# A change to a kernel

A Trainium2 kernel in raw Bass. Each change is traced through the code before it is run; then its result is given, and at the end why.

## The inputs

From the reference program:

~~~python
D_MODEL = 1024
BATCH = 1
SEQ = 256
DEPTH = 2
M_HEADS = 4
M_HEAD_DIM = 128
M_WIDTH = M_HEADS * M_HEAD_DIM
M_CHUNK = 128
CONV_WIDTH = 4
A_HEADS = 8
A_HEAD_DIM = 64
A_WIDTH = A_HEADS * A_HEAD_DIM
MOBA_BLOCK = 256
MOBA_TOPK = 3
Q_CHUNK = 16
REL_BUCKETS = 32
REL_MAX_DIST = 1024
D_FF_DENSE = 2816
N_EXPERTS = 8
TOP_K = 2
D_FF_EXPERT = 3584
N_DENSE = (DEPTH + 1) // 2
N_MOE = DEPTH // 2
EPS = 1e-6
IN_SIZES = (M_WIDTH, M_WIDTH, M_WIDTH, M_WIDTH, M_HEADS, M_HEADS, A_WIDTH, A_WIDTH, A_WIDTH, D_MODEL, D_MODEL)
IN_WIDTH = sum(IN_SIZES)
kernel_name = 'hybrid_mlstm_moba_moe_block'
_drawn_inputs = setup_inputs
def setup_inputs(seed: int = 0) -> dict:
    key = jax.random.key(seed)
    ks = jax.random.split(key, 24)
    f32 = jnp.float32
    def w(k, shape, fan_in):
        return jax.random.normal(k, shape, f32) * (fan_in ** -0.5)
    def gain(k, shape):
        return 1.0 + 0.05 * jax.random.normal(k, shape, f32)
    return {
        'x': jax.random.normal(ks[0], (BATCH, SEQ, D_MODEL), f32),
        'rel_bias': 0.1 * jax.random.normal(ks[1], (REL_BUCKETS, A_HEADS), f32),
        'mix_norm_g': gain(ks[2], (DEPTH, D_MODEL)),
        'w_in': w(ks[3], (DEPTH, D_MODEL, IN_WIDTH), D_MODEL),
        'conv_w': w(ks[4], (DEPTH, CONV_WIDTH, 2 * M_WIDTH), CONV_WIDTH),
        'conv_b': 0.02 * jax.random.normal(ks[5], (DEPTH, 2 * M_WIDTH), f32),
        'igate_b': 0.1 * jax.random.normal(ks[6], (DEPTH, M_HEADS), f32),
        'fgate_b': 3.0 + 3.0 * jax.random.uniform(ks[7], (DEPTH, M_HEADS), f32),
        'mlstm_norm_g': gain(ks[8], (DEPTH, M_WIDTH)),
        'q_norm_g': gain(ks[9], (DEPTH, A_HEAD_DIM)),
        'k_norm_g': gain(ks[10], (DEPTH, A_HEAD_DIM)),
        'w_branch_a': w(ks[11], (DEPTH, M_WIDTH, D_MODEL), M_WIDTH),
        'w_branch_b': w(ks[12], (DEPTH, A_WIDTH, D_MODEL), A_WIDTH),
        'w_out': w(ks[13], (DEPTH, D_MODEL, D_MODEL), D_MODEL),
        'ffn_norm_g': gain(ks[14], (DEPTH, D_MODEL)),
        'dense_w_gate': w(ks[15], (N_DENSE, D_MODEL, D_FF_DENSE), D_MODEL),
        'dense_w_up': w(ks[16], (N_DENSE, D_MODEL, D_FF_DENSE), D_MODEL),
        'dense_w_down': w(ks[17], (N_DENSE, D_FF_DENSE, D_MODEL), D_FF_DENSE),
        'router_w': w(ks[18], (N_MOE, D_MODEL, N_EXPERTS), D_MODEL),
        'expert_w_gate': w(ks[19], (N_MOE, N_EXPERTS, D_MODEL, D_FF_EXPERT), D_MODEL),
        'expert_w_up': w(ks[20], (N_MOE, N_EXPERTS, D_MODEL, D_FF_EXPERT), D_MODEL),
        'expert_w_down': w(ks[21], (N_MOE, N_EXPERTS, D_FF_EXPERT, D_MODEL), D_FF_EXPERT),
    }
def setup_inputs(seed=0):
    import zlib
    import numpy as np
    out = dict(_drawn_inputs(seed))
    spreads = {}
    factors = {'igate_b': 64.0, 'q_norm_g': 4.535, 'k_norm_g': 3.655}
    for name, (base, spread) in spreads.items():
        noise = np.random.default_rng([zlib.crc32(name.encode()), seed]).standard_normal(out[name].shape)
        drawn = base * np.exp(spread * noise) if base else spread * noise
        out[name] = jnp.asarray(drawn.astype(out[name].dtype))
    for name, factor in factors.items():
        out[name] = (out[name] * factor).astype(out[name].dtype)
    return out
~~~

## The kernel

This version passes the check below. Parts that the changes do not touch are left out, as marked.

~~~python
from contextlib import ExitStack
import concourse.bass as bass
from concourse import mybir
F32 = mybir.dt.float32
F32R = mybir.dt.float32r
I32 = mybir.dt.int32
ALU = mybir.AluOpType
ACT = mybir.ActivationFunctionType
AX = mybir.AxisListType.X
P = 128
D = 1024
KT = D // P
S = 256
A = S // P
# ... lines 15 to 27 left out
AHEAD = 4
COLS = 512
MIX = 60
# ... lines 31 to 47 left out
R_MIXG, R_FFNG, R_CONVW, R_CONVB, R_MNG, R_QG, R_KG = 0, 16, 32, 96, 112, 120, 122
NVEC = 124
BT = 384
def ffn_order(widths):
    order, at = [], 0
# ... lines 53 to 62 left out
def program(nc, x_in, rel_bias, mix_norm_g, w_in, conv_w, conv_b, igate_b, fgate_b, mlstm_norm_g,
# ... lines 64 to 66 left out
    with ExitStack() as ctx:
        def sb(name, shape, dt=F32):
            return ctx.enter_context(nc.sbuf_tensor(name, shape, dt))
        def sem(name):
            return ctx.enter_context(nc.semaphore(name))
# ... lines 72 to 76 left out
        hT_hi = sb("hT_hi", [P, KT, S], F32R)
        hT_lo = sb("hT_lo", [P, KT, S], F32R)
# ... lines 79 to 89 left out
        pick = sb("pick", [P, A, P], F32R)
        table = sb("table", [P, A, 3, JOBS])
        cur = sb("cur", [P, A, 4])
        from_row = sb("from_row", [P, 1], I32)
# ... lines 94 to 102 left out
        def mb(name, shape, dt=F32):
            return mix.enter_context(nc.sbuf_tensor(name, shape, dt))
# ... lines 105 to 114 left out
        def fb(name, shape, dt=F32):
            return ffn.enter_context(nc.sbuf_tensor(name, shape, dt))
# ... lines 117 to 122 left out
        def eb(name, shape, dt=F32):
            return moe.enter_context(nc.sbuf_tensor(name, shape, dt))
# ... lines 125 to 153 left out
        ob = v
# ... lines 155 to 157 left out
        pB = ctx.enter_context(nc.psum_tensor("pB", [P, 4, 512], F32))
# ... lines 159 to 171 left out
        B4, B5, B6, B7 = [pB[:, i, :] for i in range(4)]
# ... lines 173 to 219 left out
        def turns(order):
            at = {}
# ... lines 222 to 231 left out
        def _(sp):
# ... lines 233 to 236 left out
            rows = [(R_FFNG, ffn_norm_g.rearrange("l (k p) -> (l k) p", p=P)),
# ... lines 238 to 247 left out
            def load(u, src, shape):
                if u >= RAW:
                    sp.wait_ge(s["w_lo_done"], 2 * (u - RAW) + 2)
                dst = unit_slot(u).rearrange("p (k n) -> p k n", k=shape)
                sp.dma_start(dst, src).then_inc(w_loaded[u % RAW], 16)
            def k_major(w, u, c0, cols):
                wv = w.rearrange("(k p) n -> p k n", p=P)
                kn = UNIT // cols
                for i in range(w.shape[0] // P // kn):
                    load(u + i, wv[:, kn * i:kn * (i + 1), c0:c0 + cols], kn)
            def first_chunk():
                wv = w_in[0].rearrange("(k p) n -> p k n", p=P)
                for q, landed in enumerate((s["first_landed"], w_loaded[0])):
                    sp.dma_start(raw_slot(q).rearrange("p (k n) -> p k n", k=2),
                                 wv[:, 2 * q:2 * q + 2, Q0:Q0 + COLS]).then_inc(landed, 16)
                load(1, wv[:, 4:8, Q0:Q0 + COLS], 4)
            def n_major(w, u, k0, kn):
                wv = w.rearrange("(k p) n -> p k n", p=P)
                for i in range(kn // 2):
                    load(u + i, wv[:, k0 + 2 * i:k0 + 2 * i + 2, :], 2)
            def halved(w, u, k0):
                wv = w.rearrange("(k p) (h n) -> p h k n", p=P, h=2)
                sp.wait_ge(s["w_lo_done"], 2 * (u - RAW) + 2)
                sp.dma_start(unit_slot(u).rearrange("p (h k n) -> p h k n", h=2, k=2),
                             wv[:, :, k0:k0 + 2, :]).then_inc(w_loaded[u % RAW], 16)
            def dense():
                for kind, c, at, n in dense_order:
# ... lines 275 to 279 left out
                    else:
                        k_major((dense_gate if kind == "gate" else dense_up)[0], u, COLS * c, DENSE_W[c])
            def expert(e, j, first=False):
                gate, up, down = [w[0][bass.ds(e, 1)].rearrange("e (k p) n -> p (e k) n", p=P)
                                  for w in (expert_gate, expert_up, expert_down)]
                for kind, c, at, n in expert_order:
                    for q in range(n):
                        r = at + q
                        if kind == "down":
                            src = down[:, 4 * c + q:4 * c + q + 1, :]
                        else:
                            src = (gate if kind == "gate" else up)[:, 2 * q:2 * q + 2, COLS * c:COLS * (c + 1)]
                        if first and r < 2 * RAW:
                            sp.wait_ge(s["w_lo_done"], EX0 + r - 2 * RAW + 1)
                        elif first and r < RING:
# ... lines 295 to 300 left out
            for layer in range(NL):
                for i, c0 in enumerate(CHUNK_COLS):
# ... lines 303 to 306 left out
                    k_major(w_in[layer], (M0[layer] + 4 * i) // 2, c0, COLS)
                u = (M0[layer] + 4 * NCH) // 2
                for half in range(2):
# ... lines 310 to 317 stand in the diff
            with sp.Fori(1, NE) as e:
                expert(e, e)
# ... lines 320 to 330 left out
        def _(g):
# ... lines 332 to 358 left out
            for n in range(2 * A):
                g.dma_start(result_rows[P * n:P * (n + 1), :].rearrange("p (b c) -> p b c", c=P),
                            zeros[:].unsqueeze(1).broadcast_to([P, D // P, P])).then_inc(s["zeros_stored"], 16)
# ... lines 362 to 366 left out
            def move_rows(j):
                g.wait_ge(s["from_ready"], j + 1)
# ... lines 369 to 373 left out
                g.wait_ge(s["slot_ready"], j + 1)
# ... lines 375 to 393 left out
        tok, tok_spare, slot_spare = ids[:, 0:A], ids[:, 2:2 + A], ids[:, 4:5]
# ... lines 395 to 408 left out
        def _(pe):
            mm = nc.tensor.matmul
            def piece(m, work, j=0, between=None):
                pe.wait_ge(s["w_lo_done"], piece_count(m, j))
                hi, lo = w_hi[:, m % PARTS, :], w_lo[:, m % PARTS, :]
                for g, (o, (lh, ll), cols, first, swap) in enumerate(work):
                    if between and g == between[0]:
                        between[1]()
                    for n, (l, r) in enumerate(((lh, hi), (lh, lo), (ll, hi))):
                        r = r[:, cols[0]:cols[1]]
                        ins = mm(o, r if swap else l, l if swap else r, start=first and n == 0, stop=True,
                                 skip_group_check=True)
# ... lines 421 to 423 left out
            def chunk_piece(m, q, cols, banks, hi, lo, tiles, j=0, between=None):
                kn = PIECE // cols
                piece(m, [(banks[a][:, 0:cols], left(hi, lo, kn * q + i, a), (cols * i, cols * (i + 1)),
                           q == 0 and i == 0, False) for i in range(kn) for a in range(tiles)], j, between)
# ... lines 428 to 430 left out
            def turn(o, src, first=True):
                return mm(o, src, ident, is_transpose=True, start=first, stop=True, skip_group_check=True)
# ... lines 433 to 439 left out
            mm(B3[:, R_MIXG:R_FFNG], vec_rows[R_MIXG:R_FFNG, :], ident[R_MIXG:R_FFNG, R_MIXG:R_FFNG],
               is_transpose=True, start=True, stop=True, skip_group_check=True).then_inc(s["vec_psum"], 1)
# ... lines 442 to 458 left out
            def narrow(q, wq):
                pe.wait_ge(s["wg_lo_done"], wq)
                for k in range(KT):
                    pe.wait_ge(s["hT_lo_done"], 4 * q + k // 2 + 1)
                    mm(B2[0:16, 0:S], wg[:, k, :], hT_hi[:, k, :], start=(k == 0), stop=True, skip_group_check=True)
                    ins = mm(B2[0:8, 0:S], wg_hi[:, k, :], hT_lo[:, k, :], start=False, stop=True,
                             skip_group_check=True)
# ... lines 466 to 472 left out
            def halves(p4, half):
                return [p4[:, 2 * (1 - half) + a, :] for a in range(A)]
            def mixer(layer):
# ... lines 476 to 479 left out
                def chunks(a, b):
                    for t in range(a, b):
                        i, q = t // 4, t % 4
                        banks = [pA[:, 2 * (i % 2) + n, :] for n in range(2)]
                        if t < 4:
                            pe.wait_ge(s["hT_lo_done"], 8 * layer + t + 1)
                        if q == 0 and i >= 2:
                            pe.wait_ge(s["lin_evac"], NCH * layer + i - 1)
                        if t == 4:
                            pe.wait_ge(s["gate_pre"], layer + 1)
                        if i < 2:
                            piece(m0 + t, [(banks[f // 2][:, S * (f % 2):S * (f % 2 + 1)],
                                            (hT_hi[:, 2 * q + k, :], hT_lo[:, 2 * q + k, :]),
                                            (COLS * k + P * f, COLS * k + P * (f + 1)),
                                            q == 0 and k == 0 and f % 2 == 0, True)
                                           for k in range(2) for f in range(4)])
                        else:
                            chunk_piece(m0 + t, q, COLS, banks, hT_hi, hT_lo, A)
                at = 1 if layer else 3
# ... lines 499 to 507 left out
                if layer == 0:
                    pe.wait_ge(s["in_vec"], 16 * 4)
                    pe.wait_ge(s["in_qk"], 16 * 4)
                    turn(B4[:, 0:P], vec_rows).then_inc(s["vec_psum"], 1)
                    pe.wait_ge(s["in_cst"], 16)
                    pe.wait_ge(s["in_bias"], 16 * 7)
                    mm(B6[0:AH, 0:BT], rb_sb, hot_sb, start=True, stop=True).then_inc(s["brow_psum"], 1)
                pe.wait_ge(s["lf_ready"], layer + 1)
                mm(B5[:, 0:8], block_of(TRIU), LF, start=True, stop=True).then_inc(s["cum_psum"], 1)
# ... lines 517 to 527 left out
                mm(B7[:, 0:8], block_of(LAST), ST0, start=True, stop=True).then_inc(s["mulast_psum"], 1)
                chunks(9, 19)
                pe.wait_ge(s["qk_ready"], layer + 1)
                for a in range(A):
                    for h in range(MH):
                        tok = slice(P * a, P * (a + 1))
# ... lines 534 to 547 left out
                for h in range(MH):
                    mm(B6[:, P * h:P * (h + 1)], kw[:, h, :], v[:, 0, MD * h:MD * (h + 1)], start=(h == 0), stop=True,
                       skip_group_check=True)
# ... lines 551 to 585 left out
                def logits(pair):
                    if pair == 0:
                        pe.wait_ge(s["qaT_ready"], 2 * layer + 2)
                    else:
                        pe.wait_ge(s["L_ready"], AH * layer + 2 * pair)
                    for i in range(2):
                        lanes = slice(AD * i, AD * (i + 1))
                        mm(pB[:, i, 0:P], qaT[lanes, pair, 0:P], kaT[lanes, pair, 0:P], start=True, stop=True,
                           skip_group_check=True)
                    for i in range(2):
                        lanes = slice(AD * i, AD * (i + 1))
                        mm(pB[:, i, P:P + S], qaT[lanes, pair, P:S], kaT[lanes, pair, :], start=False, stop=True,
                           skip_group_check=True).then_inc(s["lg_psum"], 1)
                def turn_probs(h):
# ... lines 600 to 603 left out
                    for b in range(3):
                        ins = turn(B6[:, P * b:P * (b + 1)], L[h % 2][:, P * b:P * (b + 1)], b == 0)
                    ins.then_inc(s["PT_psum"], 1)
                def weigh(h):
                    n = AH * layer + h
                    pe.wait_ge(s["PT_ready"], n + 1)
                    if h == 4:
                        pe.wait_ge(s["o_evac"], 2 * layer + 1)
                    pt = PT[h % 2]
                    o = bank_as(B7, A, 4, AD)
                    vh = slice(AD * h, AD * (h + 1))
                    mm(o[:, 0, h % 4, :], pt[:, 0:P], av[:, 0, vh], start=(h % 4 == 0), stop=True, skip_group_check=True)
                    mm(o[:, 1, h % 4, :], pt[:, P:2 * P], av[:, 0, vh], start=False, stop=True, skip_group_check=True)
# ... lines 617 to 642 stand in the diff
                    for b in range(2):
                        for i in range(2):
                            for a in range(A):
                                k = 4 * half + 2 * b + i
                                ins = turn(pA[:, 2 * half + b, S * i + P * a:S * i + P * (a + 1)],
                                           ga[:, a, P * k:P * (k + 1)], i == 0 and a == 0)
                        ins.then_inc(s["yT_psum"], 1)
# ... lines 650 to 669 stand in the diff
            ta = turns(dense_order)
            for kind, c, at, n in dense_order:
                if kind == "gate" and c:
# ... lines 673 to 678 left out
                for q in range(n):
                    m = DN0 + at + q
                    if kind == "down" and c == len(DENSE_W) - 1:
                        piece(m, [(halves(pB, q)[a], left(aT_hi[:, c % 2], aT_lo[:, c % 2], i, a),
                                   (COLS * i, COLS * (i + 1)), False, False) for i in range(2) for a in range(A)])
                    elif kind == "down":
                        row_piece(m, q, c == 0 and q == 0, [[halves(pB, h)[a] for h in range(2)] for a in range(A)],
                                  aT_hi[:, c % 2], aT_lo[:, c % 2], A)
                    else:
                        if kind == "gate" and c == 0:
                            pe.wait_ge(s["hT_lo_done"], 4 + q + 1)
                        banks = [pA[:, (0 if kind == "gate" else 2) + a, :] for a in range(A)]
                        chunk_piece(m, q, DENSE_W[c], banks, hT_hi, hT_lo, A)
                    for cc, pos in ta.items():
                        if pos == at + q:
                            pe.wait_ge(s["act_done"], cc + 1)
                            for b in range(2):
                                for i in range(2 if DENSE_W[cc] == COLS else 1):
                                    for a in range(A):
                                        k = (2 * b + i) if DENSE_W[cc] == COLS else b
# ... lines 699 to 712 left out
            for a in range(A):
                ins = mm(B5[:, 16:24], block_of(ONES), sel[:, a, :], start=False, stop=True, skip_group_check=True)
# ... lines 715 to 719 left out
            def gather(j):
                pe.wait_ge(s["pick_ready"], j + 1)
                for b in range(2):
                    o = bank_as(pB[:, 1 + b, :], 4, P)
                    for i in range(4):
                        k = 4 * b + i
                        for n, (a, src) in enumerate(((0, g_hi), (1, g_hi), (0, g_lo), (1, g_lo))):
                            ins = mm(o[:, i, :], src[:, a, P * k:P * (k + 1)], pick[:, a, :],
                                     start=(i == 0 and n == 0), stop=True, skip_group_check=True)
                    ins.then_inc(s["gather_psum"], 1)
            def gather_rows(j):
                pe.wait_ge(s["rows_gathered"], 16 * j)
                for b in range(2):
                    for i in range(4):
                        k = 4 * b + i
                        ins = turn(pB[:, 1 + b, P * i:P * (i + 1)], xg_rows[:, P * k:P * (k + 1)], i == 0)
                    ins.then_inc(s["gather_psum"], 1)
            def last_piece(m, q, half, j):
                pe.wait_ge(s["w_lo_done"], piece_count(m, j))
                c = (NCX - 1) % 2
                cols = slice(512 * half, 512 * (half + 1))
                for l, r in ((ex_hi, w_hi), (ex_hi, w_lo), (ex_lo, w_hi)):
# ... lines 742 to 762 stand in the diff
                for a in range(A):
                    o = pA[:, a, :] if half else pB[:, 1 + a, :]
                    for n, src in enumerate((hT_hi, hT_lo)):
                        ins = mm(bank_as(o, 4, P), spread[:, a, :], y_half(src, half), start=(n == 0), stop=(n == 1))
                    ins.then_inc(s["scatter_psum"], 1)
            def job(j, first=False, last=False):
                for kind, c, at, n in expert_order:
                    if kind == "gate":
# ... lines 771 to 773 left out
                    if kind == "down":
                        pe.wait_ge(s["aT_lo_done"], T0 + NCX * j + c + 1)
                        if c == 0 and not first:
                            pe.wait_ge(s["y_rows_done"], 2 * j)
                    if last and c == NCX - 1 and kind == "down":
                        for half in range(2):
                            for q in range(n):
                                last_piece(EX0 + at + q, q, half, j)
                        continue
                    for q in range(n):
                        m = EX0 + at + q
                        if kind == "gate" and c == 0 and q % 2 == 0:
# ... lines 786 to 788 left out
                        else:
                            chunk_piece(m, q, COLS, [B0 if kind == "gate" else B1], hT_hi, hT_lo, 1, j=j)
                        for cc, pos in te.items():
                            if pos == at + q:
                                pe.wait_ge(s["act_done"], D0 + NCX * j + cc + 1)
                                pe.wait_ge(s["aT_lo_done"], T0 + NCX * j + cc)
# ... lines 795 to 802 stand in the diff
                            gather_rows(j + 1)
                if last:
# ... lines 805 to 808 left out
            job(0, first=True)
# ... lines 810 to 812 left out
            job(middle + 1, last=True)
        @block.scalar
        def _(eng):
# ... lines 816 to 822 left out
            cap = [EX0 + FFE + AHEAD]
            def split_to(m_end, j=0):
                while nxt[0] < min(m_end, cap[0]):
                    m = nxt[0]
                    wait_loaded(eng, m, j)
                    if m >= PARTS:
                        eng.wait_ge(s["w_used"], piece_count(m - PARTS, j))
                    f(w_hi[:, m % PARTS, :], raw_slot(m),
                      ACT.Copy).then_inc(s["w_hi_done"], 1)
                    nxt[0] += 1
            def after(m, j=0):
                split_to(m + 1 + AHEAD, j)
                eng.wait_ge(s["w_used"], piece_count(m, j))
# ... lines 836 to 874 left out
            def mixer(layer):
# ... lines 876 to 909 left out
                for a in range(A):
                    eng.wait_ge(s["sT_psum"], A * layer + a + 1)
                    f(sT[:, a], bank_as(pB[:, a, :], MH, P), ACT.Copy).then_inc(s["sT_ready"], 1)
# ... lines 913 to 916 left out
                f(caug[:, :, MD], B7[:, 0:MH], ACT.Copy).then_inc(s["c_ready"], 1)
# ... lines 918 to 932 left out
                split_to(m0 + 29 + AHEAD)
                def gate(i):
                    after(m0 + 4 * i + 3)
                    i2 = i - 7
                    dst = ga if i2 < 2 else gb
                    f(dst[:, :, 512 * (i2 % 2):512 * (i2 % 2 + 1)], pA[:, 2 * (i % 2):2 * (i % 2) + 2, :],
                      ACT.Sigmoid).then_inc(s["lin_evac"], 1)
                for b in range(2):
                    eng.wait_ge(s["haT_psum"], 2 * layer + b + 1)
                    for i in range(2):
                        h = 2 * b + i
                        ins = f(haT_hi[:, h, :], pB[:, 2 + b, S * i:S * (i + 1)], ACT.Copy,
                                scale=col(R_MNG + MH * layer + h))
                    ins.then_inc(s["haT_hi_done"], 1)
                gate(7)
                split_to(m0 + 32 + AHEAD)
                for w, (dst, row) in enumerate(((qaT, R_QG), (kaT, R_KG))):
                    eng.wait_ge(s["qaT_psum"], 2 * layer + w + 1)
                    f(dst, pB[:, 2 * w:2 * w + 2, :].rearrange("p b (t c) -> p (b t) c", t=2), ACT.Copy,
                      scale=col(row + layer)).then_inc(s["qaT_ready"], 1)
                split_to(m0 + 35 + AHEAD)
                for h in range(AH):
# ... lines 955 to 957 left out
                        ins = f(L[h % 2][:, c0:c1], L[h % 2][:, c0:c1], ACT.Exp, bias=MX[:, 2 * h + t:2 * h + t + 1],
                                accum_out=SUMS[:, 2 * h + t:2 * h + t + 1])
# ... lines 960 to 984 stand in the diff
            eng.wait_ge(s["vec_zero"], 1)
            eng.dma_start(vec_rows[R_MIXG:R_FFNG, :], mix_norm_g.rearrange("l (k p) -> (l k) p", p=P))\
# ... lines 987 to 993 left out
            for t in range(FFD):
                for c, w in enumerate(DENSE_W):
                    if t == en["gate", c]:
                        after(DN0 + t)
# ... lines 998 to 1000 left out
                    if t == ta[c]:
                        after(DN0 + t)
                        for b in range(2):
                            eng.wait_ge(s["aT_psum"], 2 * c + b + 1)
                            k = w // COLS + 1
                            f(aT_hi[:, c % 2, k * b:k * (b + 1), :], bank_as(pA[:, 2 + b, :], k, S),
                              ACT.Copy).then_inc(s["aT_hi_done"], 1)
            split_to(DN0 + FFD + AHEAD)
            for half in range(2):
                after(DN0 + FFD - 2 + half)
# ... lines 1011 to 1023 left out
            def gathered(j):
                for b in range(2):
                    eng.wait_ge(s["gather_psum"], 2 * j + b + 1)
                    for i in range(4):
                        k = 4 * b + i
                        ins = f(hT_hi[:, k, 0:P], pB[:, 1 + b, P * i:P * (i + 1)], ACT.Copy,
                                scale=col(R_FFNG + KT + k))
                    ins.then_inc(s["xg_hi_done"], 1)
            def output_hi():
                for half in range(2):
                    eng.wait_ge(s["half_used"], 4 * half + 4)
                    f(y_half(hT_hi, half), bank_as(pA[:, 2 + half, :], 4, P), ACT.Copy,
                      scale=gslot).then_inc(s["y_hi_done"], 1)
            def output_rows(j, first):
                eng.wait_ge(s["slot_ready"], j + 1)
                if not first:
# ... lines 1040 to 1043 left out
            def job(j, first=False, last=False):
                if last:
                    cap[0] = EX0 + FFE
                for t in range(FFE):
                    for c in range(NCX):
                        if t == ee["gate", c]:
                            after(EX0 + t, j)
                            eng.wait_ge(s["act_done"], D0 + NCX * j + c)
                            f(ex_sg[:], B0, ACT.Silu).then_inc(s["silu_done"], 1)
                        if t == te[c]:
                            after(EX0 + t, j)
                            eng.wait_ge(s["aT_psum"], T0 + NCX * j + c + 1)
                            f(ex_hi[:, c % 2], bank_as(B4, 4, P), ACT.Copy).then_inc(s["aT_hi_done"], 1)
# ... lines 1057 to 1063 stand in the diff
                        after(EX0 + t, j)
                        gathered(j + 1)
                if not last:
                    after(EX0 + FFE - 1, j)
                    nxt[0] -= FFE
                    output_rows(j, first)
# ... lines 1070 to 1074 left out
            job(0, first=True)
# ... lines 1076 to 1078 left out
            job(middle + 1, last=True)
        @block.vector
        def _(eng):
# ... lines 1082 to 1088 left out
            cap = [EX0 + FFE + AHEAD]
            def split_to(m_end, j=0):
                while nxt[0] < min(m_end, cap[0]):
                    m = nxt[0]
                    eng.wait_ge(s["w_hi_done"], piece_count(m, j))
                    tt(w_lo[:, m % PARTS, :], raw_slot(m),
                       w_hi[:, m % PARTS, :].bitcast(F32), ALU.subtract).then_inc(s["w_lo_done"], 1)
                    nxt[0] += 1
            def after(m, j=0):
                split_to(m + 1 + AHEAD, j)
                eng.wait_ge(s["w_used"], piece_count(m, j))
# ... lines 1100 to 1120 left out
            def mixer(layer):
# ... lines 1122 to 1197 left out
                for a in range(A):
# ... lines 1199 to 1217 left out
                    if a == 0:
                        link(ins)
                        split_to(m0 + 26 + AHEAD)
                ins.then_inc(s["cell_ss"], 1)
                split_to(m0 + 27 + AHEAD)
# ... lines 1223 to 1225 left out
                tt(sov, sov, CRMS.unsqueeze(2).broadcast_to([P, A * MH, MD]), ALU.mult).then_inc(s["ha_ready"], 1)
# ... lines 1227 to 1229 left out
                split_to(m0 + 29 + AHEAD)
                for b in range(2):
                    eng.wait_ge(s["haT_hi_done"], 2 * layer + b + 1)
                    for i in range(2):
                        h = 2 * b + i
                        ins = stt(haT_lo[:, h, :], pB[:, 2 + b, S * i:S * (i + 1)], col(R_MNG + MH * layer + h),
# ... lines 1236 to 1238 left out
                link(nc.vector.reciprocal(QRMS, QRMS))
                qkh = aqk[:].rearrange("p w a (h d) -> p (w a h) d", h=AH)
                tt(qkh, qkh, QRMS.unsqueeze(2).broadcast_to([P, 4 * AH, AD]), ALU.mult).then_inc(s["qkn_ready"], 1)
# ... lines 1242 to 1248 stand in the diff
                    o, l = pB[:, h % 2, :], L[h % 2]
                    if n == 0:
                        eng.wait_ge(s["toep_loaded"], 16)
# ... lines 1252 to 1254 left out
                    nc.vector.tensor_reduce(MX[:, 2 * h:2 * h + 1], l[:, 0:P], AX, ALU.max)
                    link(nc.vector.tensor_reduce(MX[:, 2 * h + 1:2 * h + 2], l[:, P:P + S], AX, ALU.max))
                    ts(MX[:, 2 * h:2 * h + 2], MX[:, 2 * h:2 * h + 2], -1.0, None, ALU.mult).then_inc(s["L_ready"], 1)
# ... lines 1258 to 1264 stand in the diff
                        o4 = bank_as(B7, A, 4, AD)
                        for a in range(A):
                            r = sums.rearrange("p (h a) -> p a h", a=A)[:, a, :].unsqueeze(2).broadcast_to([P, 4, AD])
# ... lines 1268 to 1274 stand in the diff
                       obT_hi[:, 2 * b:2 * b + 2, :].bitcast(F32), ALU.subtract).then_inc(s["obT_lo_done"], 1)
                eng.wait_ge(s["lin_evac"], NCH * (layer + 1))
                def part(t, a, half):
                    return t[:, a, 512 * half:512 * (half + 1)]
                for half in range(2):
                    after(m0 + 45 + 2 * half)
                    for a in range(A):
                        ins = tt(part(ga, a, half), halves(pA, half)[a], part(ga, a, half), ALU.mult)
                link(ins)
                after(m0 + 49)
                for a in range(A):
                    link(tt(part(gb, a, 0), halves(pB, 0)[a], part(gb, a, 0), ALU.mult))
                    ins = tt(part(ga, a, 0), part(ga, a, 0), part(gb, a, 0), ALU.add)
                ins.then_inc(s["y_ready"], 1)
                for b in range(4):
                    if b == 2:
                        eng.wait_ge(s["w_used"], piece_count(m0 + 51, 0))
                        for a in range(A):
# ... lines 1293 to 1305 stand in the diff
            def add_banks(half):
                for a in range(A):
                    y = x[:, a, 512 * half:512 * (half + 1)]
                    tt(y, halves(pB, half)[a], y, ALU.add).then_inc(s["x_ready"], 1)
# ... lines 1310 to 1316 left out
            for t in range(FFD):
                for c, w in enumerate(DENSE_W):
                    if t == en["up", c]:
                        after(DN0 + t)
# ... lines 1321 to 1326 left out
                    if t == ta[c]:
                        after(DN0 + t)
                        for b in range(2):
                            k = w // COLS + 1
# ... lines 1331 to 1394 left out
            def choose(j):
                hj = sm(104, JOBS)
                prod = sm(120, 3 * A * JOBS).rearrange("p (a e) -> p a e", e=JOBS)
                hw = hj.unsqueeze(1).broadcast_to([P, 3 * A, JOBS])
# ... lines 1399 to 1406 left out
                lk(nc.vector.tensor_reduce(cur[:, :, 0:3], prod.rearrange("p (a i) e -> p a i e", a=A), AX, ALU.add))
                assert ch[0] == CHOOSE
                for a in range(A):
                    ins = ts(pick[:, a, :], cst[:, IOTA, :], cur[:, a, 0:1], None, ALU.is_equal)
                ins.then_inc(s["pick_ready"], 1)
            def choose_first():
                for a in range(A):
# ... lines 1414 to 1419 stand in the diff
            NCX, D0 = len(EXPERT_W), len(DENSE_W)
            T0 = 2 * D0
            def gathered(j):
                for b in range(2):
                    eng.wait_ge(s["xg_hi_done"], 2 * j + b + 1)
                    for i in range(4):
                        k = 4 * b + i
                        ins = stt(hT_lo[:, k, 0:P], pB[:, 1 + b, P * i:P * (i + 1)], col(R_FFNG + KT + k),
                                  hT_hi[:, k, 0:P].bitcast(F32), ALU.mult, ALU.subtract)
                    ins.then_inc(s["xg_lo_done"], 1)
            def output_lo():
                for half in range(2):
                    eng.wait_ge(s["y_hi_done"], half + 1)
                    stt(y_half(hT_lo, half), bank_as(pA[:, 2 + half, :], 4, P), gslot,
                        y_half(hT_hi, half).bitcast(F32), ALU.mult, ALU.subtract).then_inc(s["y_lo_done"], 1)
            def add_half(half):
                for a in range(A):
                    eng.wait_ge(s["scatter_psum"], 2 * half + a + 1)
                    y = x[:, a, 512 * half:512 * (half + 1)]
                    tt(y, pA[:, a, :] if half else pB[:, 1 + a, :], y, ALU.add).then_inc(s["added"], 1)
# ... lines 1440 to 1442 left out
            def job(j, first=False, last=False):
                if last:
                    cap[0] = EX0 + FFE
                for t in range(FFE):
                    for c in range(NCX):
                        if t == ee["up", c]:
                            after(EX0 + t, j)
# ... lines 1450 to 1452 left out
                        if t == te[c]:
                            after(EX0 + t, j)
                            eng.wait_ge(s["aT_hi_done"], T0 + NCX * j + c + 1)
                            tt(ex_lo[:, c % 2], bank_as(B4, 4, P), ex_hi[:, c % 2].bitcast(F32),
# ... lines 1457 to 1475 stand in the diff
                    if t == 75 and not last:
                        after(EX0 + t, j)
                        gathered(j + 1)
                if not last:
                    after(EX0 + FFE - 1, j)
# ... lines 1481 to 1483 left out
                if last:
# ... lines 1485 to 1488 left out
            split_to(EX0 + AHEAD)
            gathered(0)
            job(0, first=True)
# ... lines 1492 to 1494 left out
            job(middle + 1, last=True)
# ... lines 1496 to 1539 left out
~~~

## The check

Each version is built for the chip and then run in the instruction-level simulator with its race detector on. The run must end, and the outputs must be finite and agree with the reference within bounds. A version can fail by a data race, a semaphore race, a deadlock, NaN or inf, wrong values, a read of memory that it has not written, or a refusal by the build. The simulator fills memory that was never written with NaN and refuses most reads of bytes that still belong to an earlier tile.

## Change 1, to the kernel above

~~~diff
--- before.py
+++ after.py
@@ -310,8 +310,10 @@
                     k_major(w_branch_a[layer], u + half, COLS * half, COLS)
                 for half in range(2):
                     k_major(w_branch_b[layer], u + 2 + half, COLS * half, COLS)
-                for half in range(2):
-                    k_major(w_out[layer], u + 4 + 2 * half, COLS * half, COLS)
+                wv = w_out[layer].rearrange("(k p) n -> p k n", p=P)
+                for i in range(2):
+                    for half in range(2):
+                        load(u + 4 + 2 * i + half, wv[:, 4 * i:4 * i + 4, COLS * half:COLS * (half + 1)], 4)
                 if layer == 0:
                     dense()
             expert(0, 0, first=True)
@@ -617,26 +619,26 @@
                     mm(o[:, 1, h % 4, :], pt[:, 2 * P:3 * P], av[:, 1, vh], start=False, stop=True,
                        skip_group_check=True).then_inc(s["o_psum"], 1)
                 logits(0)
-                chunks(34, 35)
+                chunks(34, 36)
                 for pair in range(AH // 2):
                     h = 2 * pair
                     turn_probs(h)
-                    chunks(35 + h, 36 + h)
+                    chunks(36 + h, 37 + h)
                     turn_probs(h + 1)
                     if pair + 1 < AH // 2:
                         logits(pair + 1)
                     weigh(h)
-                    chunks(36 + h, 37 + h)
+                    chunks(37 + h, 38 + h)
                     weigh(h + 1)
-                chunks(43, 44)
-                pe.wait_ge(s["o_evac"], 2 * layer + 2)
-                for b in range(2):
-                    for i in range(2):
-                        for a in range(A):
-                            t = 2 * b + i
-                            ins = turn(pB[:, b, S * i + P * a:S * i + P * (a + 1)], ob[:, a, P * t:P * (t + 1)],
-                                       i == 0 and a == 0)
-                    ins.then_inc(s["obT_psum"], 1)
+                def turn_ob():
+                    pe.wait_ge(s["o_evac"], 2 * layer + 2)
+                    for b in range(2):
+                        for i in range(2):
+                            for a in range(A):
+                                n = 2 * b + i
+                                ins = turn(pB[:, b, S * i + P * a:S * i + P * (a + 1)], ob[:, a, P * n:P * (n + 1)],
+                                           i == 0 and a == 0)
+                        ins.then_inc(s["obT_psum"], 1)
                 t = 44
                 def turn_y(half):
                     pe.wait_ge(s["y_ready"], 2 * layer + half + 1)
@@ -650,20 +652,22 @@
                 for n, (hi, lo, p4, done) in enumerate(((haT_hi, haT_lo, pA, "haT_lo_done"),
                                                         (obT_hi, obT_lo, pB, "obT_lo_done"))):
                     pe.wait_ge(s[done], 2 * layer + 2)
+                    turn_between = {(0, 0, 1): (2, turn_ob), (1, 1, 1): (2, lambda: turn_y(0))}
                     for half in range(2):
                         if n == 0:
                             pe.wait_ge(s["lin_evac"], NCH * layer + NCH - 1 + half)
                         for q in range(2):
                             chunk_piece(m0 + t, q, COLS, halves(p4, half), hi, lo, A,
-                                        between=(2, lambda: turn_y(0)) if (n, half, q) == (1, 1, 1) else None)
+                                        between=turn_between.get((n, half, q)))
                             t += 1
-                for half in range(2):
-                    for q in range(4):
-                        if half == 0:
-                            pe.wait_ge(s["h_parts"], 4 * layer + q + 1)
-                        chunk_piece(m0 + t, q, COLS, halves(pB, half), hT_hi, hT_lo, A,
-                                    between=(1, lambda: turn_y(1)) if (half, q) == (0, 1) else None)
-                        t += 1
+                for pair in range(2):
+                    for half in range(2):
+                        for q in (2 * pair, 2 * pair + 1):
+                            if half == 0:
+                                pe.wait_ge(s["h_parts"], 4 * layer + q + 1)
+                            chunk_piece(m0 + t, q, COLS, halves(pB, half), hT_hi, hT_lo, A,
+                                        between=(1, lambda: turn_y(1)) if (half, q) == (1, 0) else None)
+                            t += 1
             one_col = one[:]
             mixer(0)
             normed_turns(1)
@@ -742,21 +746,23 @@
                     ins = mm(pA[:, 2 + half, :], l[:, c, q, :], r[:, m % PARTS, cols], start=False, stop=True,
                              skip_group_check=True)
                 ins.then_inc(s["half_used"], 1)
-            def slots(j, rows):
-                pe.wait_ge(s["first_cur"], 1)
-                pe.wait_ge(s["pick_ready"], j + 1)
-                if not rows:
+            def slots(rows):
+                if rows:
+                    pe.wait_ge(s["first_cur"], 1)
                     for a in range(A):
-                        turn(B7[:, P * a:P * (a + 1)], pick[:, a, :].bitcast(F32), a == 0)
-                for a in range(A):
-                    ins = mm(B7[:, S:S + 2], pick[:, a, :].bitcast(F32), cur[:, a, 1:3], start=(rows and a == 0),
-                             stop=True, skip_group_check=True)
+                        ins = slot_row(a)
+                else:
+                    for a in range(A):
+                        ins = turn(B7[:, P * a:P * (a + 1)], pick[:, a, :].bitcast(F32), a == 0)
                 ins.then_inc(s["slot_psum"], 1)
+            def slot_row(a):
+                return mm(B7[:, S:S + 3], pick[:, a, :].bitcast(F32), cur[:, a, 1:4], start=(a == 0),
+                          stop=True, skip_group_check=True)
             def next_rows(j):
                 pe.wait_ge(s["pick_ready"], j + 1)
-                for a in range(A):
-                    ins = mm(B7[:, S + 4:S + 5], pick[:, a, :].bitcast(F32), tok[:, a:a + 1], start=(a == 0),
-                             stop=True, skip_group_check=True)
+                pe.wait_ge(s["slot_ready"], j)
+                for a in range(A):
+                    ins = slot_row(a)
                 ins.then_inc(s["from_psum"], 1)
             def scatter(half):
                 pe.wait_ge(s["y_lo_done"], half + 1)
@@ -795,8 +801,8 @@
                                 for k in range(4):
                                     ins = turn(B4[:, P * k:P * (k + 1)], ex_act[:, P * k:P * (k + 1)], k == 0)
                                 ins.then_inc(s["aT_psum"], 1)
-                        if at + q == 14:
-                            slots(j, not last)
+                        if at + q == 14 and (first or last):
+                            slots(first)
                         if at + q == 30 and not last:
                             next_rows(j + 1)
                         if at + q == 71 and not last:
@@ -960,25 +966,25 @@
                     ins.then_inc(s["P_ready"], 1)
                     if h == 3:
                         gate(8)
-                    split_to(m0 + 36 + h + AHEAD)
+                    split_to(m0 + 37 + h + AHEAD)
                     eng.wait_ge(s["PT_psum"], n + 1)
                     if h >= 2:
                         eng.wait_ge(s["o_psum"], n - 1)
                     f(PT[h % 2], B6[:, 0:384], ACT.Copy).then_inc(s["PT_ready"], 1)
                 gate(9)
+                gate(10)
+                split_to(m0 + 45 + AHEAD)
                 for b in range(2):
-                    split_to(m0 + 43 + AHEAD)
                     eng.wait_ge(s["obT_psum"], 2 * layer + b + 1)
                     f(obT_hi[:, 2 * b:2 * b + 2, :], bank_as(pB[:, b, :], 2, S), ACT.Copy).then_inc(s["obT_hi_done"], 1)
-                gate(10)
                 split_to(m0 + 52 + AHEAD)
                 for b in range(4):
                     if b == 2:
-                        split_to(m0 + 54 + AHEAD)
+                        split_to(m0 + 55 + AHEAD)
                     eng.wait_ge(s["yT_psum"], 4 * layer + b + 1)
                     f(hT_hi[:, 2 * b:2 * b + 2, :], bank_as(pA[:, b, :], 2, S), ACT.Copy).then_inc(s["yT_hi"], 1)
                 narrow_hi(layer + 1, f"in_wg{layer + 1}")
-                after(m0 + MIX - 4)
+                after(m0 + MIX - 3)
                 rms_half(2 * layer + 1, 0)
                 after(m0 + MIX - 1)
                 rms_half(2 * layer + 1, 1)
@@ -1057,7 +1063,7 @@
                     if t == 14:
                         split_to(EX0 + t + 1 + AHEAD, j)
                         if last:
-                            eng.wait_ge(s["slot_psum"], j + 1)
+                            eng.wait_ge(s["slot_psum"], 2)
                             f(spread[:], bank_as(B7, A, P), ACT.Copy)
                             f(gslot, B7[:, S:S + 1], ACT.Copy).then_inc(s["slot_ready"], 1)
                     if t == 75 and not last:
@@ -1242,7 +1248,7 @@
                 split_to(m0 + 35 + AHEAD)
                 for h in range(AH):
                     n = AH * layer + h
-                    split_to(m0 + min(35 + max(h - 1, 0), 42) + AHEAD)
+                    split_to(m0 + (min(35 + h, 43) if h >= 2 else 35) + AHEAD)
                     eng.wait_ge(s["lg_psum"], n + 2 - h % 2)
                     if h >= 2:
                         eng.wait_ge(s["PT_psum"], n - 1)
@@ -1258,7 +1264,7 @@
                     if h == 5 or h == 7:
                         q = h // 6
                         if q:
-                            split_to(m0 + 42 + AHEAD)
+                            split_to(m0 + 43 + AHEAD)
                         eng.wait_ge(s["o_psum"], AH * layer + 4 * q + 4)
                         sums = SUMS[:, 8 * q:8 * q + 8]
                         link(nc.vector.reciprocal(sums, sums))
@@ -1268,7 +1274,7 @@
                             dst = ob[:, a, 4 * AD * q:4 * AD * (q + 1)].rearrange("p (h d) -> p h d", h=4)
                             ins = tt(dst, o4[:, a], r, ALU.mult)
                         ins.then_inc(s["o_evac"], 1)
-                split_to(m0 + 43 + AHEAD)
+                split_to(m0 + 45 + AHEAD)
                 for b in range(2):
                     eng.wait_ge(s["obT_hi_done"], 2 * layer + b + 1)
                     tt(obT_lo[:, 2 * b:2 * b + 2, :], bank_as(pB[:, b, :], 2, S),
@@ -1293,13 +1299,13 @@
                             link(tt(part(gb, a, 1), halves(pB, 1)[a], part(gb, a, 1), ALU.mult))
                             ins = tt(part(ga, a, 1), part(ga, a, 1), part(gb, a, 1), ALU.add)
                         ins.then_inc(s["y_ready"], 1)
-                        split_to(m0 + 54 + AHEAD)
+                        split_to(m0 + 55 + AHEAD)
                     eng.wait_ge(s["yT_hi"], 4 * layer + b + 1)
                     tt(hT_lo[:, 2 * b:2 * b + 2, :], bank_as(pA[:, b, :], 2, S),
                        hT_hi[:, 2 * b:2 * b + 2, :].bitcast(F32), ALU.subtract).then_inc(s["h_parts"], 1)
                 narrow_lo(layer + 1)
                 for half in range(2):
-                    after(m0 + MIX - 5 + 4 * half)
+                    after(m0 + MIX - 3 + 2 * half)
                     add_banks(half)
             def halves(p4, half):
                 return [p4[:, 2 * (1 - half) + a, :] for a in range(A)]
@@ -1414,6 +1420,7 @@
                     ins = ts(pick[:, a, :], cst[:, IOTA, :], keys[:, a, 0:1], None, ALU.is_equal)
                 ins.then_inc(s["pick_ready"], 1)
                 gate_table()
+                nc.vector.tensor_copy(cur[:, :, 3:4], tok.unsqueeze(2))
                 ins = nc.vector.tensor_copy(cur[:, :, 0:3], table[:, :, :, 0])
                 ins.then_inc(s["first_cur"], 1)
             te, ee = turns(expert_order), ends(expert_order)
@@ -1457,19 +1464,19 @@
                                ALU.subtract).then_inc(s["aT_lo_done"], 1)
                     if t == 16 and not last:
                         split_to(EX0 + t + 1 + AHEAD, j)
-                        eng.wait_ge(s["slot_psum"], j + 1)
-                        if not first:
+                        if first:
+                            eng.wait_ge(s["slot_psum"], 1)
+                        else:
                             eng.wait_ge(s["rows_stored"], 16 * j)
                         nc.vector.tensor_copy(gslot, B7[:, S:S + 1])
                         tt(to_row[:], B7[:, S + 1:S + 2], slot_spare, ALU.add).then_inc(s["slot_ready"], 1)
                     if t == 20 and not last:
                         after(EX0 + t, j)
-                        eng.wait_ge(s["slot_psum"], j + 1)
                         choose(j + 1)
                     if t == 32 and not last:
                         split_to(EX0 + t + 1 + AHEAD, j)
                         eng.wait_ge(s["from_psum"], j + 1)
-                        nc.vector.tensor_copy(from_row[:], B7[:, S + 4:S + 5]).then_inc(s["from_ready"], 1)
+                        nc.vector.tensor_copy(from_row[:], B7[:, S + 2:S + 3]).then_inc(s["from_ready"], 1)
                     if last and t in (30, 36, 42, 48):
                         split_to(EX0 + t + 1 + AHEAD, j)
                         add_rows(t // 6 - 5)
~~~

### Trace

**Step 1. The hunks, in order.**
- sp: the `w_out` units change from half-major to (k group, half) order, still at u+4..u+7.
- PE mixer: `chunks(34, 36)` and every chunk one turn earlier. The `ob` transposes become `turn_ob`, inside a branch A piece (pB banks 0,1).
- PE mixer: `w_out` pieces run by pair, half, q. `turn_y(1)` moves from (0,1) to (1,0).
- PE experts: `slots` only in the first and last jobs. `slot_row` writes B7[:, S:S+3]. `next_rows` waits `slot_ready`.
- Scalar: split bounds up by one, `gate(10)` before the obT evacuation, `after(m0 + MIX - 3)`, `slot_psum` wait 2.
- Vector: split bounds, `after(57)`/`after(59)` before `add_banks`, `cur[:, :, 3:4]` filled from `tok`, changed `slot_psum` waits, `from_row` from column S+2.

**Step 2. Weight order.** `first_chunk` puts 4 k-tiles of 512 in one unit, so UNIT is 2048 and a piece holds 2 k-tiles. The loads give u+4 = (k0-3, half 0), u+5 = (k0-3, half 1), u+6 = (k4-7, half 0), u+7 = (k4-7, half 1). PE pieces are 52,53 = half 0 q0,1; 54,55 = half 1 q0,1; 56,57 = half 0 q2,3; 58,59 = half 1 q2,3. `kn * q + i` gives k = 2q+i, which matches. Start is at q = 0 of each half, so each bank opens once. `h_parts` is waited for q0,1 at 52,53 and q2,3 at 56,57, before half 1 uses the same k.

**Step 3. Is a pB bank overwritten before its branch B sum is read?** `halves(pB, 1)` is banks 0,1. Piece 54 starts bank 0 in group 0, but `turn_y(1)`, with its `y_ready` wait, runs only before group 1. Formerly that wait stood in piece 53, wholly before half 1. Vector reads banks 0,1 at b == 2, in `tt(part(gb, a, 1), halves(pB, 1)[a], ...)`.

Piece 54 first waits `w_lo_done` for m0+54. Vector's last split before that read is `after(m0 + 49)`, giving `split_to(m0+54)`, exclusive, so 53 is the last piece. Piece 54's low part comes from `split_to(m0 + 55 + AHEAD)`, printed after those reads. The Trainium skill says VectorE's queue is strict FIFO and that the next op normally starts only when the pipe is empty; the increment belongs to a later op than the reads. The order holds, by exactly one piece. Half 0 (banks 2,3) is read before `y_ready` 1, which `turn_y(0)` awaits in piece 51.

**Step 4. Does piece 54 wait in a circle?** Its low part needs `w_used` of 51, `h_parts` up to b = 1, and high parts up to 54. Scalar has split through 55 after `split_to(m0 + 52 + AHEAD)`. At b == 2 Scalar splits through 58 before `yT_psum` 3, while PE has retired through 53; that needs PARTS >= 5. The old text split through 57 with PE retired through 52, which also needs PARTS >= 5. PARTS is on a left-out line, but the requirement is unchanged.

**Step 5. The head loop.** PE has retired 35+h pieces' last index before `turn_probs(h)`: h = 0 gives 35, h = 3 gives 38, h = 7 gives 42. Scalar at h splits through 40+h, needing 35+h retired with five slots. Vector splits through 38 for h = 0,1 and 38+h after; at h = 3 that is 41, which Scalar made at h = 1. At h = 7, `split_to(m0 + 43 + AHEAD)` reaches 46, made by Scalar at h = 6. Chunk 36+h needs its own low part. Chunk t = 40 waits for nine `lin_evac` evacuations of its layer, the ninth supplied by `gate(8)` at h == 3. Chunks end at 43 (h = 6: 42, then 43), so none is lost or repeated.

**Step 6. `turn_ob` in piece 45.** Piece 44 waits `lin_evac` 10, from `gate(9)`; piece 46 waits 11, from `gate(10)`. `gate(10)` waits for piece 43 only. The transposes wait `o_evac` 2, so Vector has read every logit in pB 0,1. Piece 45's low part exists before that evacuation, since split 47 precedes it. After it Vector splits through 48, needing piece 43 retired. Branch B waits `obT_lo_done`, after both readers of the transposes. Piece 45 accumulates in pA banks 2,3, a different tensor from pB. Buffers that might overlay `gb` are on left-out lines.

**Step 7. End of the mixer.** Half 0 finishes at 57 and half 1 at 59. Vector's `after(57)` and `after(59)` precede the matching `add_banks`. Scalar's first `rms_half` now follows 57 too. The old 55 would have been early; it is gone.

**Step 8. Expert columns.** Old B7 columns S, S+1 held `cur` 1:3 and S+4 held the token. Now S..S+2 hold `cur` 1:4. `choose` writes only `cur[:, :, 0:3]`, so the token column survives. It is filled before `first_cur`, whose increment sits on a later Vector op. PE's job 0 call waits `first_cur`. The operands stay F32, N = 3. The wait guarding `ids` on Vector is not printed at this read.

**Step 9. Does job j read its own row?** In job 0, `slots(True)` writes the row and `slot_psum` becomes 1; Vector reads S and S+1 at t = 16 and sets `slot_ready` 1. `next_rows(1)` at piece 30 waits `pick_ready` 2 and `slot_ready` 1, then writes job 1's row; Vector awaits `from_psum` 1 at t = 32. In job 1 at t = 16 Vector reads S, S+1 with that wait already behind it. A middle job j repeats this with `slot_ready` j+1. The new PE wait adds no circle: piece 30's low part already follows t = 16 on Vector.

**Step 10. Removed waits.** `choose(j+1)` at t = 20 overwrites `cur` and `pick`. Job 0's reader is covered by `slot_psum` 1 at t = 16; later readers are `next_rows(j)`, covered by `from_psum` j at t = 32 of the previous job. In the last job `slots(False)` lacks `pick_ready`, but the previous `next_rows` had it. Its transposes clear B7's written bits, and the Trainium skill says `first_mm` clears bits, not data. Column S therefore keeps job last's gate, and Scalar reads it after `slot_psum` 2, the second and final increment printed. Vector's t = 32 read of B7 precedes these transposes through the w_lo chain.

**Step 11. Weighing.** No printed line gives a fault. The riskiest access is piece 54's start on pB bank 0 ahead of `turn_y(1)`; its `w_lo_done` wait closes it, since `split_to(m0 + 55 + AHEAD)` follows Vector's read. What remains open is unprinted: overlays of `gb` and the `ids` wait. The forecast is a pass.

Verdict before the run: it passes the check (chance of passing: 83 in 100).

### Result

The version passed the check. It also gave the right result on a Trainium2 chip.

## Why change 1 passed

A near version deadlocked:

~~~text
DeadlockException: Deadlock detected!
simulate(): machine quiescent with 16 timeline(s) still parked — deadlock:
  Core 0: DVE waits for ACT, ACT waits for DVE.
  The program has branches, so an instruction said to be still to come may never run.
  Core 0: DVE is stuck at I-10275 (TensorTensor, kernel.py:1100): w_hi_done (Sem127) is 39 and must be >= 40. ACT I-7842 (Activation, kernel.py:836) would add 1, but comes 3 instructions after I-7838, where ACT is stuck; 398 more instructions would add to it.
[cut]
~~~

From that version to this one:

~~~diff
--- before.py
+++ after.py
@@ -1249,5 +1249,5 @@
                 for h in range(AH):
                     n = AH * layer + h
-                    split_to(m0 + min(36 + max(h - 1, 0), 43) + AHEAD)
+                    split_to(m0 + (min(35 + h, 43) if h >= 2 else 35) + AHEAD)
                     eng.wait_ge(s["lg_psum"], n + 2 - h % 2)
                     if h >= 2:
~~~

The likeliest break is the start of the head loop. Before it, Scalar's `split_to(m0 + 35 + AHEAD)` makes high parts through m0+38, which is 39 in layer 0. Its next split, `split_to(m0 + 37 + h + AHEAD)`, follows head 0's `Exp`, which reads the `L[h % 2]` that Vector prepares in the same trip. Scalar's wait there is on left-out lines; `L_ready` is the likely one.

Vector may therefore ask for no more than m0+38 before its first `L_ready`. `(min(35 + h, 43) if h >= 2 else 35)` keeps that: heads 0 and 1 stop at 38. Head 2 asks for 40, which Scalar makes in trip 0; head 3 asks for 41, made in trip 1.

The near version's `min(36 + max(h - 1, 0), 43)` gives 36 for heads 0 and 1, so it asks for piece 39. The message fits: DVE's `TensorTensor` finds `w_hi_done` at 39 and needs 40, while ACT I-7842, which would add it, comes after I-7838, where ACT is stuck; each waits for the other. From head 2 on the two expressions agree, so those two trips decide the case. The rule comes from the code, and the message confirms the cycle.

The trace in hindsight. The forecast was right. Step 5 holds the deciding numbers: "Vector splits through 38 for h = 0,1 and 38+h after". It tested h = 3 and h = 7 against Scalar, but never set 38 beside Scalar's bound before the loop, also 38, so the tightest trip stayed unargued. Step 11 called another access the riskiest.

Step 7's "The old 55", following the sentence on Scalar's `rms_half`, is not Scalar's value: `after(m0 + MIX - 4)` was 56; 55 was Vector's. The conclusion stands. Step 1's "split bounds up by one" for Scalar is not exact either: the split before the obT evacuation goes from `m0 + 43 + AHEAD` to `m0 + 45 + AHEAD`, up by two; step 6 counts it correctly on Vector.

Open doubts were the overlays of `gb` and the `ids` wait, both on left-out lines, and PARTS in step 4. The pass shows no race or deadlock from them in the simulator; the separate chip run gave the right result.

To carry over. When prefetch bounds on two engines that feed each other are shifted, compare the consumer's bound in the first trips with what the producer makes before its first wait on that consumer, not only in a middle trip.
